# A change to a kernel

A Trainium2 kernel in raw Bass. Each change is traced through the code before it is run; then its result is given, and at the end why.

## The inputs

From the reference program:

~~~python
D_MODEL = 1024
BATCH = 1
SEQ = 1024
DEPTH = 1
GLA_HEADS = 4
GLA_DK = 64
GLA_DV = 128
GLA_GATE_RANK = 16
GLA_GATE_TAU = 16.0
GLA_CHUNK = 64
DIFF_HEADS = 4
DIFF_DK = 64
DIFF_DV = 2 * DIFF_DK
ROPE_DIM = DIFF_DK // 4
ROPE_THETA = 500000.0
Q_BLOCK = 128
MIX_WIDTH = GLA_HEADS * GLA_DV + DIFF_HEADS * DIFF_DV
IN_SPLITS = [
    GLA_HEADS * GLA_DK,
    GLA_HEADS * GLA_DK,
    GLA_HEADS * GLA_DV,
    GLA_GATE_RANK,
    GLA_HEADS * GLA_DV,
    2 * DIFF_HEADS * DIFF_DK,
    2 * DIFF_HEADS * DIFF_DK,
    DIFF_HEADS * DIFF_DV,
]
IN_WIDTH = int(sum(IN_SPLITS))
SPLIT_IDX = [int(v) for v in np.cumsum(IN_SPLITS)[:-1]]
PEER_HEADS = 8
PEER_NKEYS = 128
PEER_EXPERTS = PEER_NKEYS * PEER_NKEYS
PEER_QDIM = 256
PEER_TOPK = 16
PEER_TOKEN_BLOCK = 128
RMS_EPS = 1e-6
kernel_name = "hymba_gla_diffattn_peer_block"
_drawn_inputs = setup_inputs
def setup_inputs(seed: int = 0) -> dict:
    key = jax.random.key(seed)
    ks = jax.random.split(key, 24)
    f32 = jnp.float32
    L, D = DEPTH, D_MODEL
    nrm = lambda k, shape, sc: jax.random.normal(k, shape, f32) * sc
    x = jax.random.normal(ks[0], (BATCH, SEQ, D), f32)
    offsets = jax.random.randint(ks[1], (BATCH, 1), 0, 4096, dtype=jnp.int32)
    positions = (jnp.arange(SEQ, dtype=jnp.int32)[None, :] + offsets).astype(jnp.int32)
    return {
        "x": x,
        "positions": positions,
        "g_mix": 1.0 + nrm(ks[2], (L, D), 0.1),
        "w_in": nrm(ks[3], (L, D, IN_WIDTH), D ** -0.5),
        "w_gla_gate": nrm(ks[4], (L, GLA_GATE_RANK, GLA_HEADS * GLA_DK), GLA_GATE_RANK ** -0.5),
        "b_gla_gate": nrm(ks[5], (L, GLA_HEADS * GLA_DK), 0.1),
        "g_gla_out": 1.0 + nrm(ks[6], (L, GLA_DV), 0.1),
        "g_q": 1.0 + nrm(ks[7], (L, DIFF_DK), 0.1),
        "g_k": 1.0 + nrm(ks[8], (L, DIFF_DK), 0.1),
        "lambda_q1": nrm(ks[9], (L, DIFF_DK), 0.1),
        "lambda_k1": nrm(ks[10], (L, DIFF_DK), 0.1),
        "lambda_q2": nrm(ks[11], (L, DIFF_DK), 0.1),
        "lambda_k2": nrm(ks[12], (L, DIFF_DK), 0.1),
        "g_diff_sub": 1.0 + nrm(ks[13], (L, DIFF_DV), 0.1),
        "w_out": nrm(ks[14], (L, MIX_WIDTH, D), MIX_WIDTH ** -0.5),
        "g_ffn": 1.0 + nrm(ks[15], (L, D), 0.1),
        "w_peer_q": nrm(ks[16], (L, D, PEER_HEADS * PEER_QDIM), D ** -0.5),
        "peer_sub_keys": nrm(ks[17], (L, PEER_HEADS, 2, PEER_NKEYS, PEER_QDIM // 2), (PEER_QDIM // 2) ** -0.5),
        "peer_u": nrm(ks[18], (L, PEER_EXPERTS, D), D ** -0.5),
        "peer_v": nrm(ks[19], (L, PEER_EXPERTS, D), 0.5),
    }
def setup_inputs(seed=0):
    import zlib
    import numpy as np
    out = dict(_drawn_inputs(seed))
    spreads = {}
    factors = {'lambda_q1': 2.794, 'lambda_k1': 5.286}
    for name, (base, spread) in spreads.items():
        noise = np.random.default_rng([zlib.crc32(name.encode()), seed]).standard_normal(out[name].shape)
        drawn = base * np.exp(spread * noise) if base else spread * noise
        out[name] = __import__('jax').numpy.asarray(drawn.astype(out[name].dtype))
    for name, factor in factors.items():
        out[name] = (out[name] * factor).astype(out[name].dtype)
    return out
~~~

## The kernel

This version passes the check below. Parts that the changes do not touch are left out, as marked.

~~~python
from contextlib import ExitStack
import numpy as np
import concourse.bass as bass
from concourse import mybir
F32 = mybir.dt.float32
F16 = mybir.dt.float16
BF16 = mybir.dt.bfloat16
I32 = mybir.dt.int32
U32 = mybir.dt.uint32
ALU = mybir.AluOpType
ACT = mybir.ActivationFunctionType
AX = mybir.AxisListType
P = 128
SEQ = 1024
D = 1024
KT = D // P
NT = SEQ // P
HALF = 512
GLA_H, GLA_DK, GLA_DV, GLA_RANK, GLA_TAU, CHUNK = 4, 64, 128, 16, 16.0, 64
DIFF_H, DIFF_DK, DIFF_DV = 4, 64, 128
ROPE = DIFF_DK // 4
HROPE = ROPE // 2
# ... lines 23 to 25 left out
PEER_H, NKEYS, QDIM, TOPK = 8, 128, 256, 16
PICKS = PEER_H * TOPK
S_ACT = 16.0
S_W = 64.0
UNSCALE = 1.0 / (S_ACT * S_W)
BASE = 64
class Names:
    pass
class Chain:
    def __init__(self, eng, sem, at=0):
        self.eng, self.sem, self.at, self.n = eng, sem, at, 0
    def step(self, ins):
        self.n += 1
        ins.then_inc(self.sem, 1)
    def wait(self):
        self.eng.wait_ge(self.sem, self.at + self.n)
    def link(self, ins):
        self.step(ins)
        self.wait()
# ... lines 45 to 47 left out
    def sb(self, name, shape, dt=F32):
        return self.ctx.enter_context(self.nc.sbuf_tensor(f"{self.tag}_{name}", shape, dt))
    def ps(self, name, shape, dt=F32):
        return self.ctx.enter_context(self.nc.psum_tensor(f"{self.tag}_{name}", shape, dt))
    def sem(self, name):
        return self.nc.alloc_semaphore(f"{self.tag}_{name}")
def lanes(ap, *shape):
    axis = shape[0]
    return ap.unsqueeze(axis).broadcast_to(list(shape[1:]))
class Constants:
    def __init__(self, nc, io, T, S):
        self.nc, self.io, self.T = nc, io, T
# ... lines 60 to 76 left out
        self.act_step = S.sem("const_act_step")
# ... lines 78 to 103 left out
        c.step(self.nc.gpsimd.affine_select(out=self.T.ident[:], in_=self.T.ident[:], compare_op=ALU.not_equal, fill=1.0,
                                       base=0, pattern=[[-1, P]], channel_multiplier=1))
        c.step(self.nc.gpsimd.affine_select(out=self.T.causal[:], in_=self.T.causal[:], compare_op=ALU.is_ge, fill=-1e30,
                                       base=0, pattern=[[-1, P]], channel_multiplier=1))
        c.step(self.nc.gpsimd.affine_select(out=self.T.tri[:], in_=self.T.tri[:], compare_op=ALU.is_ge, fill=0.0,
                                       base=0, pattern=[[1, P]], channel_multiplier=-1))
# ... lines 110 to 143 left out
    def sines(self, act):
        act.wait_ge(self.vec_step, HROPE + 16)
        self.nc.scalar.activation(self.lame[:], self.lams[:], ACT.Exp).then_inc(self.act_step, 1)
        self.nc.scalar.activation(self.T.sin[:], self.T.sin[:], ACT.Sin).then_inc(self.act_step, 1)
        self.nc.scalar.activation(self.T.cos[:], self.T.cos[:], ACT.Sin).then_inc(self.act_step, 1)
    def finish(self, dve):
        c = Chain(dve, self.vec_step, HROPE + 16)
        dve.wait_ge(self.act_step, 3)
        c.link(self.nc.vector.scalar_tensor_tensor(self.T.neg_lam[:], self.lame[:, 1:2], -LAMBDA_INIT, self.lame[:, 0:1],
                                              ALU.add, ALU.subtract))
def split_mm(pe, out, a_hi, a_lo, b_hi, b_lo, first, last):
# ... lines 155 to 162 stand in the diff
        S = Space(nc, ctx, "a")
        const = Constants(nc, io, T, S)
        x_in = S.sb("x_in", [P, XR, D])
        junk = S.sb("junk", [P, D], F16)
        ss = S.sb("ss", [P, NT])
        rstd = S.sb("rstd", [P, NT])
        w_in = S.sb("w_in", [P, 2, 2, HALF])
        w_hi = S.sb("w_hi", [P, 2, KT, HALF], F16)
        w_lo = S.sb("w_lo", [P, 2, KT, HALF], F16)
        sq = S.sb("sq", [P, 2, HALF])
        hss = S.sb("hss", [P, 2, 8])
        hr = S.sb("hr", [P, 2, 8])
        turned = [S.ps(f"turned{b}", [P, KT, P]) for b in range(2)]
        acc = [S.ps(f"acc{b}", [P, HALF]) for b in range(4)]
        x_loaded = [S.sem(f"x_loaded{b}") for b in range(XR)]
        w_loaded = [S.sem(f"w_loaded{b}") for b in range(2)]
        squared = S.sem("squared")
        rstd_done = S.sem("rstd_done")
# ... lines 181 to 183 left out
        hi_done = S.sem("hi_done")
        lo_done = S.sem("lo_done")
        w_hi_done = S.sem("w_hi_done")
        w_lo_done = S.sem("w_lo_done")
        acc_full = S.sem("acc_full")
        acc_free = S.sem("acc_free")
        head_sq = S.sem("head_sq")
        head_ss = S.sem("head_ss")
# ... lines 192 to 203 stand in the diff
                _, c0, n = COLS[c]
                r = c * PIECES + q
                if r >= 2:
                    sp.wait_ge(w_lo_done, r - 1)
                src = io.w_in[0, 2 * q * P:(2 * q + 2) * P, c0:c0 + n].rearrange("(k p) n -> p k n", p=P)
                sp.dma_start(w_in[:, r % 2, :, 0:n], src).then_inc(w_loaded[r % 2], 16)
            def load_x(t):
                if t >= XR:
                    sp.wait_ge(x_turned, t - XR + 1)
                sp.dma_start(x_in[:, t % XR, :], io.x[0, t * P:(t + 1) * P, :]).then_inc(x_loaded[t % XR], 16)
# ... lines 214 to 222 left out
            for c in range(1, len(COLS)):
                for q in range(PIECES):
                    load_w(c, q)
# ... lines 226 to 231 stand in the diff
                c.link(nc.gpsimd.tensor_scalar(rstd[:, t:t + 1], ss[:, t:t + 1], 1.0 / D, EPS, ALU.mult, ALU.add))
                nc.gpsimd.tensor_tensor(rstd[:, t:t + 1], rstd[:, t:t + 1], T.mhalf[:, 0:1],
                                        ALU.pow).then_inc(rstd_done, 1)
# ... lines 235 to 242 left out
        def _(act):
            act.sem_inc(acc_free, BASE)
# ... lines 245 to 251 stand in the diff
                    for j in range(2):
                        k = 2 * q + j
                        last = nc.scalar.activation(w_hi[:, c % 2, k, 0:n], w_in[:, r % 2, j, 0:n], ACT.Copy,
                                                    scale=T.g_mix[:, k:k + 1])
                    last.then_inc(w_hi_done, 1)
            def square(t):
                act.wait_ge(x_loaded[t % XR], 16 * (t // XR + 1))
                if t:
                    act.wait_ge(squared, t)
                nc.scalar.activation(junk[:], x_in[:, t % XR, :], ACT.Square,
                                     accum_out=ss[:, t:t + 1]).then_inc(squared, 1)
# ... lines 263 to 265 left out
            for t in range(NT):
                act.wait_ge(x_turned, t + 1)
                nc.scalar.activation(T.act_hi[:, :, t * P:(t + 1) * P], turned[t % 2][:], ACT.Copy,
                                     scale=S_ACT).then_inc(hi_done, 1)
# ... lines 270 to 274 left out
            for half in range(2):
                if half:
                    const.sines(act)
                for j in range(4):
                    r = 4 * half + j
# ... lines 280 to 288 stand in the diff
                    for b in range(4):
                        act.wait_ge(acc_full, first_result[c] + 4 * i + b + 1)
                        if name in gains:
                            n0 = 8 * (name == "dk")
                            nc.scalar.activation(sq[:, b % 2, :], acc[b][:], ACT.Square,
                                                 scale=UNSCALE * DIFF_DK ** -0.5).then_inc(head_sq, 1)
                            act.wait_ge(head_ss, n0 + 4 * i + b + 1)
                        else:
# ... lines 297 to 307 stand in the diff
                n = COLS[c][2]
                for q in pieces:
                    r = c * PIECES + q
                    dve.wait_ge(w_hi_done, r + 1)
                    for j in range(2):
                        k = 2 * q + j
                        last = nc.vector.scalar_tensor_tensor(w_lo[:, c % 2, k, 0:n], w_in[:, r % 2, j, 0:n],
                                                              T.g_mix[:, k:k + 1], w_hi[:, c % 2, k, 0:n], ALU.mult,
                                                              ALU.subtract)
                    last.then_inc(w_lo_done, 1)
            def scale(t):
                dve.wait_ge(rstd_done, t + 1)
                nc.vector.tensor_scalar(x_in[:, t % XR, :], x_in[:, t % XR, :], rstd[:, t:t + 1], None,
                                        ALU.mult).then_inc(normed, 1)
            def rope(x, c):
# ... lines 323 to 329 stand in the diff
                c.wait()
                c.step(nc.vector.tensor_tensor(x1, tmp[0], tmp[1], ALU.subtract))
                c.link(nc.vector.tensor_tensor(x2, tmp[2], tmp[3], ALU.add))
# ... lines 333 to 335 left out
            for t in range(NT):
                dve.wait_ge(hi_done, t + 1)
                toks = slice(t * P, (t + 1) * P)
                nc.vector.scalar_tensor_tensor(T.act_lo[:, :, toks], turned[t % 2][:], S_ACT, T.act_hi[:, :, toks],
                                               ALU.mult, ALU.subtract).then_inc(lo_done, 1)
                if t + 2 < NT:
                    scale(t + 2)
                if t < PIECES:
                    dve.wait_ge(const.gain_ready, 1)
                    split_w(0, [t])
# ... lines 346 to 354 stand in the diff
                n0 = 8 * (name == "dk")
                g = gains[name]
                with dve.Fori(0, NT // 4) as i:
                    for b in range(4):
                        dve.wait_ge(head_sq, n0 + 4 * i + b + 1)
                        nc.vector.tensor_reduce(hss[:, b % 2, :], sq[:, b % 2, :].rearrange("p (h d) -> p h d", h=8),
                                                AX.X, ALU.add).then_inc(head_ss, 1)
                        dve.wait_ge(head_r, n0 + 4 * i + b + 1)
                        tile = dest[name][:, bass.ds(4 * i + b, 1), :].rearrange("p a (h d) -> p (a h) d", h=8)
                        nc.vector.scalar_tensor_tensor(tile, acc[b][:].rearrange("p (h d) -> p h d", h=8), UNSCALE,
                                                       lanes(hr[:, b % 2, :], 2, P, 8, DIFF_DK), ALU.mult,
                                                       ALU.mult).then_inc(acc_free, 1)
                        dve.wait_ge(acc_free, BASE + first_result[c - 1] + 4 * i + b + 1)
                        nc.vector.tensor_tensor(tile, tile, lanes(g[:], 1, P, 8, DIFF_DK),
# ... lines 369 to 374 stand in the diff
        def _(pe):
            def turn(t):
                pe.wait_ge(normed, t + 1)
                if t >= 2:
                    pe.wait_ge(lo_done, t - 1)
                for k in range(KT):
                    last = pe.transpose(turned[t % 2][:, k, :], x_in[:, t % XR, k * P:(k + 1) * P], T.ident[:])
                last.then_inc(x_turned, 1)
# ... lines 383 to 389 left out
            for half in range(2):
                if half:
                    pe.wait_ge(lo_done, NT)
                toks = slice(half * HALF, (half + 1) * HALF)
                for j in range(4):
                    r = 4 * half + j
                    if r >= 4:
                        pe.wait_ge(acc_free, BASE + r - 3)
# ... lines 398 to 400 left out
                                        k == 0, k == KT - 1)
                    last.then_inc(acc_full, 1)
# ... lines 403 to 409 stand in the diff
                        pe.wait_ge(acc_free, BASE - 3 + first_result[c] + 4 * i + b)
                        toks = bass.ds(i * (4 * P) + b * P, P)
                        for k in range(KT):
# ... lines 413 to 453 stand in the diff
        kv_done = S.sem("kv_done")
        state_done = S.sem("state_done")
        decay_done = S.sem("decay_done")
# ... lines 457 to 474 stand in the diff
                    pe.wait_ge(ke_out, t - 1)
                for ct in range(2):
                    last = pe.transpose(turned[t % 2][:, ct, :], ke[:, ct, t * P:(t + 1) * P], T.ident[:])
                last.then_inc(ke_turned, 1)
# ... lines 479 to 505 stand in the diff
                                     ACT.Copy).then_inc(ke_out, 1)
        @block.vector
# ... lines 508 to 550 stand in the diff
def gla_outputs(nc, io, T):
# ... lines 552 to 557 stand in the diff
        att = [[S.ps(f"att{b}{hh}", [P, 2, HALF // 2])[:, :, 0:P] for hh in range(2)] for b in range(2)]
        o = [S.ps(f"o{hh}", [P, 2, HALF // 2])[:, :, 0:GLA_DV] for hh in range(2)]
        turned = [S.ps(f"turned{b}", [P, GLA_H, P]) for b in range(2)]
# ... lines 561 to 566 stand in the diff
        rstd_done = S.sem("rstd_done")
        o_out = S.sem("o_out")
        o_turned = S.sem("o_turned")
        hi_done = S.sem("hi_done")
# ... lines 571 to 581 left out
        def _(pe):
            def scores(t):
                if t >= 2:
                    pe.wait_ge(masked, t - 1)
                for h in range(GLA_H):
                    r = slice((h % 2) * GLA_DK, (h % 2 + 1) * GLA_DK)
                    toks = slice(t * P, (t + 1) * P)
                    last = pe.matmul(att[t % 2][h % 2][:, h // 2, :], T.gqk[r, 2 + h // 2, toks], T.gqk[r, h // 2, toks],
                                     start=True, stop=True)
                last.then_inc(att_done, 1)
# ... lines 592 to 598 stand in the diff
                                     start=True, stop=False)
                    for c in range(2):
                        toks = slice(t * P + c * CHUNK, t * P + (c + 1) * CHUNK)
# ... lines 602 to 604 left out
            def turn(t):
                pe.wait_ge(o_out, t + 1)
                if t >= 2:
                    pe.wait_ge(lo_done, t - 1)
                for h in range(GLA_H):
# ... lines 610 to 635 stand in the diff
            def mask(t):
# ... lines 637 to 639 left out
                for hh in range(2):
# ... lines 641 to 666 stand in the diff
    SCALE = DIFF_DK ** -0.5
    units = [(b, h) for b in range(NT) for h in range(DIFF_H)]
    with ExitStack() as ctx:
        S = Space(nc, ctx, "d")
# ... lines 671 to 682 left out
        ss = S.sb("ss", [P, 2])
        o_s = S.sb("o_s", [P, 2, DIFF_DV])
        o_n = S.sb("o_n", [P, 2, DIFF_H, DIFF_DV])
# ... lines 686 to 690 left out
        turned = S.ps("turned", [P, DIFF_H, P])
# ... lines 692 to 703 left out
        squared = S.sem("squared")
        pool_step = S.sem("pool_step")
        rstd_done = S.sem("rstd_done")
        o_out = S.sem("o_out")
        o_turned = S.sem("o_turned")
        hi_done = S.sem("hi_done")
# ... lines 710 to 762 left out
            def turn(b):
                pe.wait_ge(o_out, DIFF_H * (b + 1))
                if b:
                    pe.wait_ge(lo_done, b)
                for h in range(DIFF_H):
                    last = pe.transpose(turned[:, h, :], o_n[:, b % 2, h, :], T.ident[:])
                last.then_inc(o_turned, 1)
# ... lines 770 to 853 left out
            def norm(u):
                b, h = units[u]
                dve.wait_ge(rstd_done, u + 1)
                if h == 0 and b >= 2:
                    dve.wait_ge(o_turned, b - 1)
                nc.vector.tensor_scalar(o_n[:, b % 2, h, :], o_s[:, u % 2, :], ss[:, u % 2:u % 2 + 1], None,
                                        ALU.mult).then_inc(o_out, 1)
# ... lines 861 to 881 left out
        S = Space(nc, ctx, "o")
        w_in = S.sb("w_in", [P, 2, D])
        w_hi = S.sb("w_hi", [P, KT, D], F16)
        w_lo = S.sb("w_lo", [P, KT, D], F16)
        x_in = S.sb("x_in", [P, 2, D])
        xs = S.sb("xs", [P, 2, D])
        junk = S.sb("junk", [P, D], F16)
        ss = S.sb("ss", [P, NT])
        acc = [S.ps(f"acc{b}", [P, D]) for b in range(2)]
        turned = [S.ps(f"turned{b}", [P, KT, P]) for b in range(2)]
# ... lines 892 to 894 left out
        w_lo_done = S.sem("w_lo_done")
        acc_done = S.sem("acc_done")
        h_done = S.sem("h_done")
        squared = S.sem("squared")
        pool_step = S.sem("pool_step")
        rstd_done = S.sem("rstd_done")
        normed = S.sem("normed")
        x_turned = S.sem("x_turned")
        hi_done = S.sem("hi_done")
# ... lines 904 to 936 left out
            def turn(t):
                pe.wait_ge(normed, t + 1)
                if t >= 2:
                    pe.wait_ge(lo_done, t - 1)
                for k in range(KT):
                    last = pe.transpose(turned[t % 2][:, k, :], xs[:, t % 2, k * P:(k + 1) * P], T.ident[:])
                last.then_inc(x_turned, 1)
# ... lines 944 to 991 left out
S_U = 64.0
# ... lines 993 to 1001 left out
        self.nc, self.T, self.ring = nc, T, ring
        rows = io.peer_u[0, first * P:(first + count) * P, :]
# ... lines 1004 to 1039 left out
    def turn(self, pe, c, b):
        pe.wait_ge(self.u_loaded[b], c * 16 + 16)
        pe.wait_ge(self.u_all_done, BASE + c * self.ring + b)
        for k in range(KT):
            last = pe.transpose(self.u_ps[:, k, :], self.u_in[b][:, k * P:(k + 1) * P], self.T.ident[:])
        last.then_inc(self.u_turned, 1)
# ... lines 1046 to 1063 left out
        toks = slice(half * HALF, (half + 1) * HALF)
# ... lines 1065 to 1079 left out
        S = Space(nc, ctx, "r")
        E = EarlyTiles(nc, io, T, S, EARLY_R, 0, EARLY_R * PEER_H)
        w_in = S.sb("w_in", [P, KT, QDIM])
        w_hi = [S.sb(f"w_hi{b}", [P, KT, QDIM], F16) for b in range(2)]
        w_lo = [S.sb(f"w_lo{b}", [P, KT, QDIM], F16) for b in range(2)]
# ... lines 1085 to 1108 left out
        w_lo_done = S.sem("w_lo_done")
# ... lines 1110 to 1132 left out
            def step(hh, b, last):
                h = 2 * hh + b
                if not last:
                    sp.wait_ge(w_lo_done, h + 2)
                    load_w(h + 2)
                for r in range(EARLY_R):
                    E.keep(sp, h, r)
                    if not (last and b):
                        E.load(sp, h + 1, r)
# ... lines 1142 to 1180 left out
            def step(hh, b, last):
                h = 2 * hh + b
                E.turn(pe, h, 0)
                if not (last and b):
                    queries(h + 1, 1 - b)
                    scores(h + 1)
                E.hidden(pe, h, 0, 0)
                E.turn(pe, h, 1)
                E.hidden(pe, h, 0, 1)
                E.hidden(pe, h, 1, 0)
                E.hidden(pe, h, 1, 1)
# ... lines 1192 to 1216 left out
            def split_w(h, slot):
                act.wait_ge(w_loaded, 16 * h + 16)
                nc.scalar.activation(w_in[:], w_in[:], ACT.Copy, scale=S_W).then_inc(w_scaled, 1)
                act.wait_ge(w_scaled, h + 1)
                nc.scalar.activation(w_hi[slot][:], w_in[:], ACT.Copy).then_inc(w_hi_done, 1)
# ... lines 1222 to 1236 left out
            def step(hh, b, last):
                h = 2 * hh + b
                E.split(act, h, 0)
                if not last:
                    split_w(h + 2, b)
                if not (last and b):
                    act.wait_ge(scored, 4 * h + 4)
                    queries_out(h + 1)
                    scores_out(h + 1)
                E.gelu(act, h, 0, 0)
                E.split(act, h, 1)
                E.gelu(act, h, 0, 1)
                act.wait_ge(shifted, h + 1)
                nc.scalar.activation(weight[:], weight[:], ACT.Exp).then_inc(weighted, 1)
                E.gelu(act, h, 1, 0)
                E.gelu(act, h, 1, 1)
# ... lines 1253 to 1275 left out
            def step(hh, b, last):
                h = 2 * hh + b
                E.low(pool, h, 0)
                if not last:
                    low_w(h + 2, b)
                E.low(pool, h, 1)
                for n in range(2):
                    pool.wait_ge(found, 2 * h + n + 1)
                    got = match[:, n].rearrange("p (t k) a -> p t k a", t=NT)
                    nc.gpsimd.tensor_tensor(got, got, top_f[:, b, :, n, :].unsqueeze(2).broadcast_to(
                        [P, NT, TOPK, TOPK]), ALU.mult).then_inc(matched, 1)
# ... lines 1287 to 1367 left out
        S = Space(nc, ctx, "e")
# ... lines 1369 to 1373 left out
        w_hi = S.sb("w_hi", [P, SEQ])
# ... lines 1375 to 1382 left out
        key1_t, key2_t, w_lo = T.picked_t
# ... lines 1384 to 1465 left out
            def step(blk, last):
                for b in range(EARLY_S):
                    E.keep(sp, blk, b)
                    if not last:
                        E.load(sp, blk + 1, b)
                    if b >= 1:
                        sp.wait_ge(out, BASE + blk * STEPS + b * (STEPS // 2))
                        sp.dma_start(T.dense.rearrange("(c b) j r -> c b j r", b=2)[blk, b - 1],
                                     stage[b - 1][:].rearrange("p i t -> p (i t)")).then_inc(stored[b - 1], 16)
# ... lines 1475 to 1490 left out
        S = Space(nc, ctx, "f")
# ... lines 1492 to 1563 left out
            def turn(n, m):
                pe.wait_ge(u_loaded[m % 2], n * 8 + (16 - 8 * (m % 2)))
                pe.wait_ge(u_lo_done, BASE + n)
                for k in range(KT):
                    last = pe.transpose(u_ps[:, k, :], u_in[m % 2][:, k * P:(k + 1) * P], T.ident[:])
                last.then_inc(u_turned, 1)
# ... lines 1570 to 1590 left out
            def step(c, m, y_too=True, u_too=True, early=False):
                n = c * LOOP + m
                if u_too and not early:
                    turn(n + 1, m + 1)
                if not early:
                    hidden(n, m)
                if y_too:
                    outputs(2 * c + m // GROUP - 1, (m // GROUP + 1) % 2, m % GROUP)
# ... lines 1599 to 1712 left out
    T = Names()
    T.ident = S.sb("ident", [P, P])
    T.causal = S.sb("causal", [P, P])
    T.tri = S.sb("tri", [P, P])
    T.iota = S.sb("iota", [P, P])
    T.iota_i = S.sb("iota_i", [P, P], I32)
    T.mhalf = S.sb("mhalf", [P, 8])
    T.eps = S.sb("eps", [P, 8])
    T.g_mix = S.sb("g_mix", [P, KT])
    T.g_ffn = S.sb("g_ffn", [P, KT])
    T.g_sub = S.sb("g_sub", [P, 1])
    T.b_gate = S.sb("b_gate", [P, 2])
    T.g_gla = S.sb("g_gla", [P, GLA_DV])
    T.g_q = S.sb("g_q", [P, DIFF_DK])
    T.g_k = S.sb("g_k", [P, DIFF_DK])
    T.w_gate = S.sb("w_gate", [GLA_RANK, GLA_H * GLA_DK])
    T.sin = S.sb("sin", [P, NT, HROPE])
    T.cos = S.sb("cos", [P, NT, HROPE])
    T.neg_lam = S.sb("neg_lam", [P, 1])
    T.act_hi = S.sb("act_hi", [P, KT, SEQ], F16)
    T.act_lo = S.sb("act_lo", [P, KT, SEQ], F16)
    return T
def allocate_diff(S, T):
    T.dq = S.sb("dq", [P, NT, HALF])
    T.dk = S.sb("dk", [P, NT, HALF])
# ... lines 1738 to 1744 stand in the diff
    with nc.cleanup_on_exit():
# ... lines 1746 to 1750 left out
        T = allocate_constants(Space(nc, whole, "p"))
        T.dense, T.kept = dense, kept
# ... lines 1753 to 1758 left out
                T.state = S.sb("state", [P, NCH, 2, GLA_DV])
# ... lines 1760 to 1762 left out
        T.h = Space(nc, whole, "p").sb("h", [P, NT, D])
# ... lines 1764 to 1774 left out
def kernel(**inputs):
# ... lines 1776 to 1781 left out
    for name in _INS:
        a = _np.ascontiguousarray(inputs[name])
        arrays[f"in_{name}"] = a
        io.__dict__[name] = nc.dram_tensor(f"in_{name}", a.shape, _mybir.dt.from_np(a.dtype),
                                           kind="ExternalInput").ap()
    io.out = nc.dram_tensor("out", (1, SEQ, D), F32, kind="ExternalOutput").ap()
# ... lines 1788 to 1790 left out
~~~

## The check

Each version is built for the chip and then run in the instruction-level simulator with its race detector on. The run must end, and the outputs must be finite and agree with the reference within bounds. A version can fail by a data race, a semaphore race, a deadlock, NaN or inf, wrong values, a read of memory that it has not written, or a refusal by the build. The simulator fills memory that was never written with NaN and refuses most reads of bytes that still belong to an earlier tile.

## Change 1, to the kernel above

~~~diff
--- before.py
+++ after.py
@@ -155,8 +155,9 @@
     pe.matmul(out, a_hi, b_hi, start=first, stop=False)
     pe.matmul(out, a_hi, b_lo, start=False, stop=False)
     return pe.matmul(out, a_lo, b_hi, start=False, stop=last)
-COLS = [("qk", 0, 512), ("gv", 512, 512), ("gr", 1040, 512), ("dq", 1552, 512), ("dk", 2064, 512),
-        ("dv", 2576, 512), ("ga", 1024, GLA_RANK)]
+COLS = [("qk", 0, 512), ("ga", 1024, GLA_RANK), ("gv", 512, 512), ("gr", 1040, 512), ("dq", 1552, 512),
+        ("dk", 2064, 512), ("dv", 2576, 512)]
+GA_T = SEQ // 4
 XR = 4
 def project_in(nc, io, T):
     with ExitStack() as ctx:
@@ -192,12 +193,26 @@
         head_r = S.sem("head_r")
         head_normed = S.sem("head_normed")
         rot_step = S.sem("rot_step")
+        keep_done = S.sem("keep_done")
+        ga_out = S.sem("ga_out")
+        gate_done = S.sem("gate_done")
+        z_done = S.sem("z_done")
+        soft_step = S.sem("soft_step")
+        soft_done = S.sem("soft_done")
+        gate_step = S.sem("gate_step")
+        cum_done = S.sem("cum_done")
         roped = S.sem("roped")
         block = ctx.enter_context(nc.Block())
         PIECES = KT // 2
         gains = {"dq": T.g_q, "dk": T.g_k}
         dest = {"gv": T.gv, "gr": T.gr, "dq": T.dq, "dk": T.dk, "dv": T.dv}
-        first_result = [8 * c for c in range(len(COLS))]
+        first_result = [0]
+        for name, _, _ in COLS:
+            first_result.append(first_result[-1] + (4 if name == "ga" else 8))
+        keep = sq[:].rearrange("p a b -> p (a b)")
+        z, soft = x_in[:, 0:2], x_in[:, 2:4]
+        ga = x_in[0:GLA_RANK, 3]
+        gate = [x[:].rearrange("p k t -> p (k t)") for x in turned]
         @block.sync
         def _(sp):
             def load_w(c, q):
@@ -226,6 +241,9 @@
         @block.gpsimd
         def _(pool):
             const.masks(pool)
+            nc.gpsimd.memset(keep, 1.0).then_inc(keep_done, 1)
+            pool.wait_ge(keep_done, 1)
+            nc.gpsimd.memset(keep.rearrange("p (c s) -> p c s", s=CHUNK)[:, :, 0:1], 0.0).then_inc(keep_done, 1)
             c = Chain(pool, pool_step)
             for t in range(NT):
                 pool.wait_ge(squared, t + 1)
@@ -245,7 +263,7 @@
             def split_w(c, pieces=range(PIECES)):
                 n = COLS[c][2]
                 if c >= 2:
-                    act.wait_ge(acc_full, 8 * (c - 1))
+                    act.wait_ge(acc_full, first_result[c - 1])
                 for q in pieces:
                     r = c * PIECES + q
                     act.wait_ge(w_loaded[r % 2], 16 * (r // 2 + 1))
@@ -280,9 +298,25 @@
                     act.wait_ge(acc_full, r + 1)
                     nc.scalar.activation(T.gqk[:, j, half * HALF:(half + 1) * HALF], acc[r % 4][:], ACT.Copy,
                                          scale=UNSCALE).then_inc(acc_free, 1)
-            for c in range(1, len(COLS) - 1):
-                split_w(c + 1)
+            split_w(2)
+            for r in range(4):
+                act.wait_ge(acc_full, first_result[1] + r + 1)
+                nc.scalar.activation(ga[:, r * GA_T:(r + 1) * GA_T], acc[r][0:GLA_RANK, 0:GA_T], ACT.Copy,
+                                     scale=UNSCALE).then_inc(ga_out, 1)
+            act.wait_ge(ga_out, 4)
+            act.sem_inc(acc_free, 4)
+            for c in range(2, len(COLS)):
+                if c + 1 < len(COLS):
+                    split_w(c + 1)
                 name = COLS[c][0]
+                if name == "gr":
+                    steps = Chain(act, soft_step)
+                    act.wait_ge(z_done, 2)
+                    steps.link(nc.scalar.activation(soft, z, ACT.Abs))
+                    steps.link(nc.scalar.activation(soft, soft, ACT.Exp, scale=-1.0))
+                    nc.scalar.activation(soft, soft, ACT.Ln, bias=1.0).then_inc(soft_done, 1)
+                if name == "dq":
+                    act.wait_ge(cum_done, 2)
                 if name == "dv":
                     act.wait_ge(acc_free, BASE + first_result[c])
                 with act.Fori(0, NT // 4) as i:
@@ -297,11 +331,6 @@
                             f = ACT.Silu if name == "gr" else ACT.Copy
                             nc.scalar.activation(dest[name][:, bass.ds(4 * i + b, 1), :].rearrange("p a n -> p (a n)"),
                                                  acc[b][:], f, scale=UNSCALE).then_inc(acc_free, 1)
-            c = len(COLS) - 1
-            for half in range(2):
-                act.wait_ge(acc_full, first_result[c] + half + 1)
-                nc.scalar.activation(T.ga[:, half * HALF:(half + 1) * HALF], acc[half][0:GLA_RANK, :], ACT.Copy,
-                                     scale=UNSCALE).then_inc(acc_free, 1)
         @block.vector
         def _(dve):
             def split_w(c, pieces=range(PIECES)):
@@ -323,7 +352,8 @@
                 v = x[:].rearrange("p t (h d) -> p t h d", d=DIFF_DK)
                 x1, x2 = v[:, :, :, 0:HROPE], v[:, :, :, HROPE:ROPE]
                 shape = [P, NT, 8, HROPE]
-                tmp = [x_in[:, n, 0:NT * 8 * HROPE].rearrange("p (t h d) -> p t h d", t=NT, h=8) for n in range(4)]
+                tmp = [x_in[:, 2 + n // 2, n % 2 * HALF:(n % 2 + 1) * HALF].rearrange(
+                    "p (t h d) -> p t h d", t=NT, h=8) for n in range(4)]
                 cos, sin = (w[:].unsqueeze(2).broadcast_to(shape) for w in (T.cos, T.sin))
                 for n, (u, w) in enumerate(((x1, cos), (x2, sin), (x2, cos), (x1, sin))):
                     c.step(nc.vector.tensor_tensor(tmp[n], u, w, ALU.mult))
@@ -346,9 +376,22 @@
             split_w(1)
             const.tables(dve)
             turning = Chain(dve, rot_step)
-            for c in range(1, len(COLS)):
-                if c > 1:
+            for c in range(2, len(COLS) + 1):
+                if c < len(COLS):
                     split_w(c)
+                if COLS[c - 1][0] == "gv":
+                    for ct in range(2):
+                        dve.wait_ge(gate_done, ct + 1)
+                        nc.vector.tensor_scalar(z[:, ct, :], gate[ct], T.b_gate[:, ct:ct + 1], None,
+                                                ALU.add).then_inc(z_done, 1)
+                    dve.wait_ge(z_done, 2)
+                    dve.wait_ge(soft_done, 1)
+                    dve.wait_ge(keep_done, 2)
+                    steps = Chain(dve, gate_step)
+                    steps.link(nc.vector.scalar_tensor_tensor(z, z, 0.0, soft, ALU.min, ALU.subtract))
+                    for ct in range(2):
+                        nc.vector.tensor_tensor_scan(T.cum[:, ct, :], keep, z[:, ct, :], 0.0, ALU.mult,
+                                                     ALU.add).then_inc(cum_done, 1)
                 if COLS[c - 1][0] not in gains:
                     continue
                 name = COLS[c - 1][0]
@@ -369,6 +412,8 @@
                                                 ALU.mult).then_inc(head_normed, 1)
                 if name == "dq":
                     const.finish(dve)
+                    gr = T.gr[:].rearrange("p t (h v) -> p (t h) v", v=GLA_DV)
+                    turning.link(nc.vector.tensor_tensor(gr, gr, lanes(T.g_gla[:], 1, P, NT * GLA_H, GLA_DV), ALU.mult))
                 dve.wait_ge(head_normed, n0 + NT)
                 rope(dest[name], turning)
         @block.tensor
@@ -403,7 +448,16 @@
                     for t in turns:
                         turn(t)
                         break
-            for c in range(1, len(COLS) - 1):
+            pe.wait_ge(w_lo_done, PIECES * 2)
+            for r in range(4):
+                pe.wait_ge(acc_free, BASE - 3 + first_result[1] + r)
+                toks = slice(r * GA_T, (r + 1) * GA_T)
+                for k in range(KT):
+                    last = split_mm(pe, acc[r][0:GLA_RANK, 0:GA_T], w_hi[:, 1, k, 0:GLA_RANK],
+                                    w_lo[:, 1, k, 0:GLA_RANK], T.act_hi[:, k, toks], T.act_lo[:, k, toks],
+                                    k == 0, k == KT - 1)
+                last.then_inc(acc_full, 1)
+            for c in range(2, len(COLS)):
                 pe.wait_ge(w_lo_done, PIECES * (c + 1))
                 with pe.Fori(0, NT // 4) as i:
                     for b in range(4):
@@ -413,41 +467,33 @@
                             last = split_mm(pe, acc[b][:], T.act_hi[:, k, toks], T.act_lo[:, k, toks],
                                             w_hi[:, c % 2, k, :], w_lo[:, c % 2, k, :], k == 0, k == KT - 1)
                         last.then_inc(acc_full, 1)
-            c = len(COLS) - 1
-            pe.wait_ge(w_lo_done, PIECES * (c + 1))
-            for half in range(2):
-                pe.wait_ge(acc_free, BASE - 3 + first_result[c] + half)
-                toks = slice(half * HALF, (half + 1) * HALF)
-                for k in range(KT):
-                    last = split_mm(pe, acc[half][0:GLA_RANK, :], w_hi[:, c % 2, k, 0:GLA_RANK],
-                                    w_lo[:, c % 2, k, 0:GLA_RANK], T.act_hi[:, k, toks], T.act_lo[:, k, toks],
-                                    k == 0, k == KT - 1)
-                last.then_inc(acc_full, 1)
+                if COLS[c][0] == "gv":
+                    pe.wait_ge(ga_out, 4)
+                    for ct in range(2):
+                        for half in range(2):
+                            toks = slice(half * HALF, (half + 1) * HALF)
+                            last = pe.matmul(gate[ct][:, toks], T.w_gate[:, ct * P:(ct + 1) * P], ga[:, toks],
+                                             start=True, stop=True)
+                        last.then_inc(gate_done, 1)
 NCH = SEQ // CHUNK
 def gla_states(nc, io, T):
+    KVR = 4
     with ExitStack() as ctx:
         S = Space(nc, ctx, "b")
         lent = [x[:].rearrange("p k t -> p (k t)").bitcast(F32).rearrange("p (a c t) -> p a c t", a=2, c=2)
                 for x in (T.act_hi, T.act_lo)]
-        z, cum, grow = lent[0][:, 0], lent[0][:, 1], lent[1][:, 0]
+        soft, grow = lent[0][:, 0], lent[1][:, 0]
         ke_n = lent[1][:, 1].rearrange("p c t -> p (c t)").rearrange("p (t n) -> p t n", t=NT)
-        soft = S.sb("soft", [P, 2, SEQ])
-        keep = S.sb("keep", [P, SEQ])
         fall = S.sb("fall", [P, 2, SEQ])
         ke = S.sb("ke", [P, 2, SEQ])
         decay = S.sb("decay", [P, 2, NCH])
-        gate = [S.ps(f"gate{c}", [P, SEQ]) for c in range(2)]
         turned = [S.ps(f"turned{b}", [P, 2, P]) for b in range(2)]
-        kv = [S.ps(f"kv{c}", [P, 2, 2 * GLA_DV]) for c in range(2)]
-        gate_done = S.sem("gate_done")
+        kv = [S.ps(f"kv{b}", [P, 2, HALF // 2])[:, :, 0:GLA_DV] for b in range(KVR)]
         vec_step = S.sem("vec_step")
-        act_step = S.sem("act_step")
-        keep_done = S.sem("keep_done")
-        z_done = S.sem("z_done")
-        soft_done = S.sem("soft_done")
-        cum_done = S.sem("cum_done")
         fall_ready = S.sem("fall_ready")
+        fall_done = S.sem("fall_done")
         factor = S.sem("factor")
+        zeroed = S.sem("zeroed")
         ke_done = S.sem("ke_done")
         ke_turned = S.sem("ke_turned")
         ke_out = S.sem("ke_out")
@@ -457,18 +503,9 @@
         block = ctx.enter_context(nc.Block())
         @block.gpsimd
         def _(pool):
-            c = Chain(pool, keep_done)
-            c.link(nc.gpsimd.memset(keep[:], 1.0))
-            c.step(nc.gpsimd.memset(keep[:].rearrange("p (c s) -> p c s", s=CHUNK)[:, :, 0:1], 0.0))
-            c.step(nc.gpsimd.memset(T.state[:, 0], 0.0))
+            nc.gpsimd.memset(T.state[:, 0], 0.0).then_inc(zeroed, 1)
         @block.tensor
         def _(pe):
-            for ct in range(2):
-                for half in range(2):
-                    toks = slice(half * HALF, (half + 1) * HALF)
-                    last = pe.matmul(gate[ct][:, toks], T.w_gate[:, ct * P:(ct + 1) * P], T.ga[:, toks],
-                                     start=True, stop=True)
-                last.then_inc(gate_done, 1)
             pe.wait_ge(ke_done, 2)
             for t in range(NT):
                 if t >= 2:
@@ -479,27 +516,24 @@
             for t in range(NT):
                 pe.wait_ge(ke_out, t + 1)
                 for c in range(2):
-                    if t:
-                        pe.wait_ge(state_done, 2 * t + c - 1)
+                    n = 2 * t + c
+                    if n >= KVR:
+                        pe.wait_ge(state_done, n - KVR + 1)
                     rows = slice(c * CHUNK, (c + 1) * CHUNK)
-                    for ct in range(2):
-                        last = pe.matmul(kv[c][:, ct, :], ke_n[rows, t, ct * P:(ct + 1) * P],
-                                         T.gv[rows, t, ct * 2 * GLA_DV:(ct + 1) * 2 * GLA_DV], start=True, stop=True)
+                    for head in range(GLA_H):
+                        ct, hh = head // 2, head % 2
+                        last = pe.matmul(kv[n % KVR][hh * GLA_DK:(hh + 1) * GLA_DK, ct, :],
+                                         ke_n[rows, t, head * GLA_DK:(head + 1) * GLA_DK],
+                                         T.gv[rows, t, head * GLA_DV:(head + 1) * GLA_DV], start=True, stop=True)
                     last.then_inc(kv_done, 1)
         @block.scalar
         def _(act):
-            c = Chain(act, act_step)
             for ct in range(2):
-                act.wait_ge(z_done, ct + 1)
-                c.link(nc.scalar.activation(soft[:, ct, :], z[:, ct, :], ACT.Abs))
-                c.link(nc.scalar.activation(soft[:, ct, :], soft[:, ct, :], ACT.Exp, scale=-1.0))
-                nc.scalar.activation(soft[:, ct, :], soft[:, ct, :], ACT.Ln, bias=1.0).then_inc(soft_done, 1)
+                act.wait_ge(fall_ready, ct + 1)
+                nc.scalar.activation(fall[:, ct, :], fall[:, ct, :], ACT.Exp, scale=1.0 / GLA_TAU).then_inc(fall_done, 1)
             for ct in range(2):
-                act.wait_ge(cum_done, ct + 1)
-                nc.scalar.activation(grow[:, ct, :], cum[:, ct, :], ACT.Exp, scale=1.0 / GLA_TAU).then_inc(factor, 1)
-                nc.scalar.activation(soft[:, ct, :], cum[:, ct, :], ACT.Exp, scale=-1.0 / GLA_TAU).then_inc(factor, 1)
-                act.wait_ge(fall_ready, ct + 1)
-                nc.scalar.activation(fall[:, ct, :], fall[:, ct, :], ACT.Exp, scale=1.0 / GLA_TAU).then_inc(factor, 1)
+                nc.scalar.activation(grow[:, ct, :], T.cum[:, ct, :], ACT.Exp, scale=1.0 / GLA_TAU).then_inc(factor, 1)
+                nc.scalar.activation(soft[:, ct, :], T.cum[:, ct, :], ACT.Exp, scale=-1.0 / GLA_TAU).then_inc(factor, 1)
             for t in range(NT):
                 act.wait_ge(ke_turned, t + 1)
                 nc.scalar.activation(ke_n[:, t, :], turned[t % 2][:].rearrange("p a b -> p (a b)"),
@@ -508,43 +542,31 @@
         def _(dve):
             c = Chain(dve, vec_step)
             for ct in range(2):
-                dve.wait_ge(gate_done, ct + 1)
-                nc.vector.tensor_scalar(z[:, ct, :], gate[ct][:], T.b_gate[:, ct:ct + 1], None,
-                                        ALU.add).then_inc(z_done, 1)
-            gr = T.gr[:].rearrange("p t (h v) -> p (t h) v", v=GLA_DV)
-            c.link(nc.vector.tensor_tensor(gr, gr, lanes(T.g_gla[:], 1, P, NT * GLA_H, GLA_DV), ALU.mult))
-            dve.wait_ge(keep_done, 3)
-            for ct in range(2):
-                dve.wait_ge(soft_done, ct + 1)
-                c.link(nc.vector.scalar_tensor_tensor(z[:, ct, :], z[:, ct, :], 0.0, soft[:, ct, :], ALU.min,
-                                                      ALU.subtract))
-                nc.vector.tensor_tensor_scan(cum[:, ct, :], keep[:], z[:, ct, :], 0.0, ALU.mult,
-                                             ALU.add).then_inc(cum_done, 1)
-                dve.wait_ge(cum_done, ct + 1)
-                by_chunk = cum[:, ct, :].rearrange("p (c s) -> p c s", s=CHUNK)
+                by_chunk = T.cum[:, ct, :].rearrange("p (c s) -> p c s", s=CHUNK)
                 nc.vector.tensor_tensor(fall[:, ct, :].rearrange("p (c s) -> p c s", s=CHUNK),
                                         by_chunk[:, :, CHUNK - 1:CHUNK].broadcast_to([P, NCH, CHUNK]), by_chunk,
                                         ALU.subtract).then_inc(fall_ready, 1)
             for ct in range(2):
-                dve.wait_ge(factor, 3 * ct + 3)
+                dve.wait_ge(fall_done, ct + 1)
+                nc.vector.tensor_tensor(ke[:, ct, :], T.gqk[:, 2 + ct, :], fall[:, ct, :], ALU.mult).then_inc(ke_done, 1)
+            dve.wait_ge(zeroed, 1)
+            dve.wait_ge(ke_done, 2)
+            for ct in range(2):
+                dve.wait_ge(factor, 2 * ct + 2)
                 q, k = T.gqk[:, ct, :], T.gqk[:, 2 + ct, :]
-                c.step(nc.vector.scalar_tensor_tensor(q, grow[:, ct, :], GLA_DK ** -0.5, q, ALU.mult, ALU.mult))
-                nc.vector.tensor_tensor(ke[:, ct, :], k, fall[:, ct, :], ALU.mult).then_inc(ke_done, 1)
-                dve.wait_ge(ke_done, ct + 1)
-                c.step(nc.vector.tensor_tensor(k, k, soft[:, ct, :], ALU.mult))
                 nc.vector.tensor_copy(decay[:, ct, :], grow[:, ct, :].rearrange("p (c s) -> p c s", s=CHUNK)[:, :,
                                       CHUNK - 1]).then_inc(decay_done, 1)
+                c.step(nc.vector.scalar_tensor_tensor(q, grow[:, ct, :], GLA_DK ** -0.5, q, ALU.mult, ALU.mult))
+                c.step(nc.vector.tensor_tensor(k, k, soft[:, ct, :], ALU.mult))
             dve.wait_ge(decay_done, 2)
             for n in range(NCH - 1):
                 dve.wait_ge(kv_done, n + 1)
                 if n:
                     dve.wait_ge(state_done, n)
                 for ct in range(2):
-                    for hh in range(2):
-                        r = slice(hh * GLA_DK, (hh + 1) * GLA_DK)
-                        last = nc.vector.scalar_tensor_tensor(
-                            T.state[r, n + 1, ct, :], T.state[r, n, ct, :], decay[r, ct, n:n + 1],
-                            kv[n % 2][r, ct, hh * GLA_DV:(hh + 1) * GLA_DV], ALU.mult, ALU.add)
+                    last = nc.vector.scalar_tensor_tensor(T.state[:, n + 1, ct, :], T.state[:, n, ct, :],
+                                                          decay[:, ct, n:n + 1], kv[n % KVR][:, ct, :], ALU.mult,
+                                                          ALU.add)
                 last.then_inc(state_done, 1)
 def by_parity(ap, hh):
     return ap.rearrange("p (c h v) -> p c h v", c=2, h=2)[:, :, hh, :]
@@ -552,6 +574,7 @@
     with ExitStack() as ctx:
         S = Space(nc, ctx, "g")
         att_m = S.sb("att_m", [P, 2, GLA_H, P])
+        o_s = S.sb("o_s", [P, 2, HALF])
         sq = S.sb("sq", [P, 2, HALF])
         ss = S.sb("ss", [P, NT, GLA_H])
         o_n = S.sb("o_n", [P, 2, GLA_H, GLA_DV])
@@ -561,6 +584,7 @@
         att_done = S.sem("att_done")
         masked = S.sem("masked")
         o_done = S.sem("o_done")
+        o_free = S.sem("o_free")
         squared = S.sem("squared")
         summed = S.sem("summed")
         pool_step = S.sem("pool_step")
@@ -592,7 +616,7 @@
             def outputs(t):
                 pe.wait_ge(masked, t + 1)
                 if t:
-                    pe.wait_ge(o_out, t)
+                    pe.wait_ge(o_free, t)
                 for h in range(GLA_H):
                     r = slice((h % 2) * GLA_DK, (h % 2 + 1) * GLA_DK)
                     last = pe.matmul(o[h % 2][:, h // 2, :], att_m[:, t % 2, h, :], T.gv[:, t, h * GLA_DV:(h + 1) * GLA_DV],
@@ -610,26 +634,28 @@
                     last = pe.transpose(turned[t % 2][:, h, :], o_n[:, t % 2, h, :], T.ident[:])
                 last.then_inc(o_turned, 1)
             scores(0)
-            for t in range(NT + 1):
+            for t in range(NT + 2):
                 if t + 1 < NT:
                     scores(t + 1)
                 if t < NT:
                     outputs(t)
-                if t:
-                    turn(t - 1)
+                if t >= 2:
+                    turn(t - 2)
         @block.scalar
         def _(act):
-            for t in range(NT + 1):
+            for t in range(NT + 2):
                 if t < NT:
                     act.wait_ge(o_done, t + 1)
                     if t >= 2:
-                        act.wait_ge(summed, t - 1)
+                        act.wait_ge(o_out, t - 1)
                     for hh in range(2):
-                        last = nc.scalar.activation(by_parity(sq[:, t % 2, :], hh), o[hh], ACT.Square)
-                    last.then_inc(squared, 1)
-                if t:
-                    act.wait_ge(o_turned, t)
-                    nc.scalar.activation(T.act_hi[:, 0:GLA_H, (t - 1) * P:t * P], turned[(t - 1) % 2][:], ACT.Copy,
+                        last = nc.scalar.activation(by_parity(o_s[:, t % 2, :], hh), o[hh], ACT.Copy)
+                    last.then_inc(o_free, 1)
+                    act.wait_ge(o_free, t + 1)
+                    nc.scalar.activation(sq[:, t % 2, :], o_s[:, t % 2, :], ACT.Square).then_inc(squared, 1)
+                if t >= 2:
+                    act.wait_ge(o_turned, t - 1)
+                    nc.scalar.activation(T.act_hi[:, 0:GLA_H, (t - 2) * P:(t - 1) * P], turned[t % 2][:], ACT.Copy,
                                          scale=S_ACT).then_inc(hi_done, 1)
         @block.vector
         def _(dve):
@@ -641,26 +667,28 @@
                     last = nc.vector.tensor_tensor(by_parity(att_m[:, t % 2].rearrange("p h c -> p (h c)"), hh),
                                                    att[t % 2][hh], lanes(T.tri[:], 1, P, 2, P), ALU.mult)
                 last.then_inc(masked, 1)
+            def norm(t):
+                dve.wait_ge(squared, t + 1)
+                nc.vector.tensor_reduce(ss[:, t, :], sq[:, t % 2, :].rearrange("p (h v) -> p h v", h=GLA_H), AX.X,
+                                        ALU.add).then_inc(summed, 1)
+                dve.wait_ge(rstd_done, t + 1)
+                if t >= 2:
+                    dve.wait_ge(o_turned, t - 1)
+                for h in range(GLA_H):
+                    cols = slice(h * GLA_DV, (h + 1) * GLA_DV)
+                    last = nc.vector.scalar_tensor_tensor(o_n[:, t % 2, h, :], o_s[:, t % 2, cols], ss[:, t, h:h + 1],
+                                                          T.gr[:, t, cols], ALU.mult, ALU.mult)
+                last.then_inc(o_out, 1)
             mask(0)
-            for t in range(NT + 1):
+            for t in range(NT + 2):
                 if t + 1 < NT:
                     mask(t + 1)
-                if t < NT:
-                    dve.wait_ge(squared, t + 1)
-                    nc.vector.tensor_reduce(ss[:, t, :], sq[:, t % 2, :].rearrange("p (h v) -> p h v", h=GLA_H), AX.X,
-                                            ALU.add).then_inc(summed, 1)
-                    dve.wait_ge(rstd_done, t + 1)
-                    if t >= 2:
-                        dve.wait_ge(o_turned, t - 1)
-                    for h in range(GLA_H):
-                        last = nc.vector.scalar_tensor_tensor(o_n[:, t % 2, h, :], o[h % 2][:, h // 2, :], ss[:, t, h:h + 1],
-                                                              T.gr[:, t, h * GLA_DV:(h + 1) * GLA_DV], ALU.mult,
-                                                              ALU.mult)
-                    last.then_inc(o_out, 1)
-                if t:
-                    dve.wait_ge(hi_done, t)
-                    toks = slice((t - 1) * P, t * P)
-                    nc.vector.scalar_tensor_tensor(T.act_lo[:, 0:GLA_H, toks], turned[(t - 1) % 2][:], S_ACT,
+                if 1 <= t <= NT:
+                    norm(t - 1)
+                if t >= 2:
+                    dve.wait_ge(hi_done, t - 1)
+                    toks = slice((t - 2) * P, (t - 1) * P)
+                    nc.vector.scalar_tensor_tensor(T.act_lo[:, 0:GLA_H, toks], turned[t % 2][:], S_ACT,
                                                    T.act_hi[:, 0:GLA_H, toks], ALU.mult,
                                                    ALU.subtract).then_inc(lo_done, 1)
 def diff_attention(nc, io, T):
@@ -1738,7 +1766,7 @@
     T.dv = S.sb("dv", [P, NT, HALF])
 def allocate_gla(S, T):
     T.gqk = S.sb("gqk", [P, 4, SEQ])
-    T.ga = S.sb("ga", [GLA_RANK, SEQ])
+    T.cum = S.sb("cum", [P, 2, SEQ])
     T.gv = S.sb("gv", [P, NT, HALF])
     T.gr = S.sb("gr", [P, NT, HALF])
 def stage(nc, program, io, T):
~~~

### Trace

1. The diff, in order.
   - `COLS`: "ga" moves to index 1. `GA_T` = 256.
   - Semaphores `keep_done`, `ga_out`, `gate_done`, `z_done`, `soft_step`, `soft_done`, `gate_step` and `cum_done` move into or join `project_in`. `first_result` becomes cumulative. `keep` views `sq`; `z`, `soft` and `ga` view `x_in`; `gate` views PSUM `turned`.
   - Pool: two memsets of `keep`.
   - Act: `split_w` waits on `first_result[c - 1]`; ga is evacuated early; Abs/Exp/Ln run under "gr"; a `cum_done` wait is added under "dq"; the old ga tail goes.
   - DVE: `tmp` moves to x_in slots 2 and 3. Under "gv" come z, the `soft_done` wait and the scan. The `T.gr` product moves under "dq".
   - PE: ga in four 256-token pieces into `acc[r]`; gate matmuls after gv.
   - `gla_states`: reads `T.cum`, uses four `kv` tiles, one recurrence per ct.
   - `gla_outputs`: `o_s`, `o_free`, a pipeline one step longer.
   - `allocate_gla`: `T.cum` replaces `T.ga`.

2. Counts first. `first_result` = [0, 8, 12, 20, 28, 36, 44, 52]. PE's ga pieces wait for `acc_free` BASE+5 to BASE+8, each being the release of the same bank by qk result 4 to 7. Act waits `acc_full` 9 to 12, then `ga_out` 4, then `act.sem_inc(acc_free, 4)` gives BASE+12. The first gv wait is BASE-3+12 = BASE+9, covered. The "dv" wait is BASE+44, equal to 8+4+8+8+8+8. These counts agree.

3. Are the borrowed buffers free? `ga` (x_in slot 3) is written by Act after its `x_turned` waits up to 8, so the last transpose has read the slot. `soft` overwrites it only after `z_done` 2, which follows `gate_done` 2, and PE has read `ga` by then. `gate` reuses `turned` after PE's `pe.wait_ge(lo_done, NT)`. A gate half is 512 fp32, one bank, as the Trainium skill's PSUM page requires of a matmul. `keep` is filled by Pool, DVE waits `keep_done` 2, and Act's Square into `sq` waits `cum_done` 2. These close.

4. Now the weight ring, since Act, DVE and sync all meet in it. `PIECES = KT // 2` is 4 and r = 4c + q. Sync: `if r >= 2: sp.wait_ge(w_lo_done, r - 1)`, loading slot r % 2. Act's `split_w` waits `w_loaded[r % 2]` at 16 * (r // 2 + 1). DVE's `split_w` adds one to `w_lo_done` per piece. So Act can finish only two pieces beyond what DVE has done; a whole column is four pieces. Act's `split_w(c)` therefore cannot end unless DVE is itself inside `split_w(c)`.

5. Act's order after qk: `split_w(2)`, ga evacuation, then the loop. For c = 2 (gv): `split_w(3)`, then the gv copies. For c = 3 (gr): `split_w(4)` first, since `c + 1 < len(COLS)`, and only afterwards `act.wait_ge(z_done, 2)`, Abs, Exp, and Ln with `soft_done`.

6. DVE's order: `split_w(1)`, tables, then c = 2: `split_w(2)`, with `COLS[1]` = "ga", so `continue`. For c = 3: `split_w(3)`, bringing `w_lo_done` to 16, then `COLS[2]` = "gv": wait `gate_done`, write z, and `dve.wait_ge(soft_done, 1)`. `split_w(4)` comes only in the c = 4 trip, after that wait.

7. Question: can Act get through `split_w(4)` while DVE stands at `soft_done`?
   - r = 16: sync needs `w_lo_done` 15; 16 is reached. It loads, and Act splits it.
   - r = 17: needs 16; reached. Act splits it.
   - r = 18: sync needs `w_lo_done` 17. The seventeenth increment belongs to DVE's piece r = 16 in `split_w(4)`. Act waits `w_loaded[0]` >= 16 * 10 = 160, while nine loads of slot 0 (r = 0, 2, ..., 16) give 144.
   
   So Act waits for sync, sync for DVE, and DVE for `soft_done`, which Act issues after the split. The cycle is closed.

8. Could something else supply the seventeenth increment? PE's `pe.wait_ge(w_lo_done, PIECES * (c + 1))` fits exactly four per column, and DVE's printed `split_w` provides them all. Only `w_in` slots 0 and 1 exist (`[P, 2, 2, HALF]`). Lines 214 to 222 hold the earlier loads, but the printed loop from column 1 onward calls `load_w(c, q)` in ascending order, so r = 18 carries its wait. DVE's z write is before the wait and cannot release Act, which has not reached `z_done` yet.

9. Does the earlier arrangement show the same offset for dq? At dq (c = 4) Act runs `split_w(5)` before the head loop, and DVE handles dq in its c = 5 trip after `split_w(5)`. The two are in step there. The gate work is a column earlier on DVE than on Act: DVE does it with `COLS[c - 1]` = "gv", Act with "gr". The offset is specific to the new block.

10. Remaining places, briefly. `kv[n % 4]` is reused after `state_done` n-3, the release of the same tile. Each head of a pair writes its own 64 partitions. In `gla_states`, state reads chunk 0 after `zeroed`. k is overwritten only after `ke_done` 2. In `gla_outputs`, `o_s[t % 2]` is reused after `o_out` t-1, and `sq[t % 2]` is also covered, because that `o_out` follows the reduce. At t = 9, `turned[t % 2]` is slot 1, matching token tile 7. Norm(7) runs at DVE trip 8, within `1 <= t <= NT`. No other failure emerges.

11. Forecast: the cycle of step 7 depends on no timing and occurs before any output is stored. Sync stalls on piece 18, Act in `split_w(4)`, DVE at `soft_done`; PE completes gv and its gate matmuls, reaches at most part of gr, and then starves. The run should stop in a deadlock.

Verdict before the run: it deadlocks (chance of passing: 3 in 100).

### Result

The version deadlocked.

~~~text
DeadlockException: Deadlock detected!
simulate(): machine quiescent with 15 timeline(s) still parked — deadlock:
  Core 0: DVE waits for ACT, ACT waits for SP, SP waits for DVE.
  The program has branches, so an instruction said to be still to come may never run.
  Core 0: DVE is stuck at I-756 (EventSemaphore, just before kernel.
~~~

## Trying a fix

Step 7 found it: "DVE waits for ACT" is `soft_done`, "ACT waits for SP" is the load of r = 18, and "SP waits for DVE" is `w_lo_done` 17. The added gate block must issue `soft_done` before Act enters `split_w(4)`, as DVE does its share then.

~~~diff
--- before.py
+++ after.py
@@ -307,6 +307,4 @@
             act.sem_inc(acc_free, 4)
             for c in range(2, len(COLS)):
-                if c + 1 < len(COLS):
-                    split_w(c + 1)
                 name = COLS[c][0]
                 if name == "gr":
@@ -316,4 +314,6 @@
                     steps.link(nc.scalar.activation(soft, soft, ACT.Exp, scale=-1.0))
                     nc.scalar.activation(soft, soft, ACT.Ln, bias=1.0).then_inc(soft_done, 1)
+                if c + 1 < len(COLS):
+                    split_w(c + 1)
                 if name == "dq":
                     act.wait_ge(cum_done, 2)
~~~

Act now waits `z_done` 2 after the gv copies and `split_w(3)`, which are all that DVE and PE need to reach the gate. `soft_done` then frees DVE to join `split_w(4)`. No count or allocation changes. The wait for `cum_done` lies after DVE's scan. The remaining risk is a hidden fault: PE and DVE now read `T.w_gate`, `T.b_gate` and `T.g_gla` inside `project_in`, where their load waits are likely in left-out lines. Chance of passing: 77 in 100.

The patched version passed the check.

The check passes with Act's split of column 4 placed after `soft_done`, so the deadlock is cured; the patched version was not run on a chip. The gate work stays in `project_in`. What goes is the chance for Act to split pieces 16 and 17 before its gate activations. The try's "must issue `soft_done` before Act enters `split_w(4)`" is stricter than the ring asks: any place after Act's gv copies and before its third piece of that column, r = 18, would break the cycle. The forecast's "likely in left-out lines" about the loads of `T.w_gate`, `T.b_gate` and `T.g_gla` was a guess; the pass shows no fault there, not which wait covers them. No other printed wait needs the same move.

## Why change 1 failed

The rule is in the code: the two-slot `w_in` ring lets Act run at most two pieces ahead of DVE, so a wait between two of DVE's column splits may depend only on what Act issues before its third piece of the next column. Before the change, the gate's waits stood in `gla_states`, where no weight ring runs.

A chip would hang too (not run): these are ordinary semaphore waits, and the Trainium skill's hang page names unsatisfiable waits as a cause of hangs.

The trace in hindsight. Steps 4 to 7 decided it, and their counts hold: `w_lo_done` at 16 against the 17 needed, 144 against 160. Step 8 leans on the left-out earlier loads, but the printed `load_w` carries its own wait and the printed loop covers the columns from 1 onward. The failing run confirms the ring of engines, not the exact semaphores. The reuse checks of steps 3 and 10 are supported by the patched version, whose only difference is the moved call.

To carry over. When a wait on another engine's result is put between two refills of a shared weight ring, compare where each engine issues that result and its own refill, and count how many pieces the ring lets one engine run ahead of the other.
